# A change to a kernel

A Trainium2 kernel in Tile. Each change is traced through the code before it is run; then its result is given, and at the end why.

## The inputs

From the reference program:

~~~python
D_MODEL = 1024
BATCH = 1
SEQ = 512
DEPTH = 2
A_PATTERNS = ((128, 1), (512, 4), (2048, 16))
A_GROUPS = 3
A_HEADS = 8
A_HEAD_DIM = 64
A_WIDTH = A_HEADS * A_HEAD_DIM
A_BLOCK = 128
M_HEADS = 16
M_Q_LORA = 256
M_KV_LORA = 128
M_NOPE = 64
M_ROPE = 32
M_V = 64
M_WIDTH = M_HEADS * M_V
ROPE_THETA = 10000.0
Q_BLOCK = 128
REL_BUCKETS = 32
REL_MAX_DIST = 2048
N_BIAS_HEADS = A_GROUPS * A_HEADS
EPS = 1e-6
NEG_INF = -1e30
SPLIT_SIZES = (3 * A_GROUPS * A_WIDTH, A_WIDTH, M_Q_LORA, M_KV_LORA, M_ROPE, M_WIDTH, 2 * D_MODEL)
D_IN = sum(SPLIT_SIZES)
SPLIT_IDX = tuple(sum(SPLIT_SIZES[:i + 1]) for i in range(len(SPLIT_SIZES) - 1))
kernel_name = 'hybrid_dilated_mla_gated_block'
_drawn_inputs = setup_inputs
def setup_inputs(seed: int = 0) -> dict:
    key = jax.random.key(seed)
    ks = jax.random.split(key, 16)
    n = jax.random.normal
    f32 = jnp.float32
    x = n(ks[0], (BATCH, SEQ, D_MODEL), f32)
    c = n(ks[1], (BATCH, D_MODEL), f32)
    positions = jnp.broadcast_to(jnp.arange(SEQ, dtype=jnp.int32)[None], (BATCH, SEQ))
    w_ada = n(ks[2], (DEPTH, D_MODEL, 3 * D_MODEL), f32) * (0.5 * D_MODEL ** -0.5)
    b_ada = n(ks[3], (DEPTH, 3 * D_MODEL), f32) * 0.01
    norm_g = 1.0 + 0.01 * n(ks[4], (DEPTH, D_MODEL), f32)
    w_in = n(ks[5], (DEPTH, D_MODEL, D_IN), f32) * D_MODEL ** -0.5
    q_norm_g = 1.0 + 0.01 * n(ks[6], (DEPTH, M_Q_LORA), f32)
    w_uq = n(ks[7], (DEPTH, M_Q_LORA, M_HEADS * (M_NOPE + M_ROPE)), f32) * M_Q_LORA ** -0.5
    kv_norm_g = 1.0 + 0.01 * n(ks[8], (DEPTH, M_KV_LORA), f32)
    w_ukv = n(ks[9], (DEPTH, M_KV_LORA, M_HEADS * (M_NOPE + M_V)), f32) * M_KV_LORA ** -0.5
    w_out_a = n(ks[10], (DEPTH, A_WIDTH, D_MODEL), f32) * A_WIDTH ** -0.5
    w_out_b = n(ks[11], (DEPTH, M_WIDTH, D_MODEL), f32) * M_WIDTH ** -0.5
    w_o = n(ks[12], (DEPTH, D_MODEL, D_MODEL), f32) * D_MODEL ** -0.5
    rel_bias = n(ks[13], (REL_BUCKETS, N_BIAS_HEADS), f32) * 0.5
    final_norm_g = 1.0 + 0.01 * n(ks[14], (D_MODEL,), f32)
    return {'x': x, 'c': c, 'positions': positions, 'w_ada': w_ada, 'b_ada': b_ada, 'norm_g': norm_g,
            'w_in': w_in, 'q_norm_g': q_norm_g, 'w_uq': w_uq, 'kv_norm_g': kv_norm_g, 'w_ukv': w_ukv,
            'w_out_a': w_out_a, 'w_out_b': w_out_b, 'w_o': w_o, 'rel_bias': rel_bias, 'final_norm_g': final_norm_g}
def setup_inputs(seed=0):
    import zlib
    import numpy as np
    out = dict(_drawn_inputs(seed))
    spreads = {}
    factors = {'b_ada': 8.0,
     'norm_g': 8.0,
     'q_norm_g': 8.0,
     'w_uq': 2.794,
     'kv_norm_g': 8.0,
     'rel_bias': 4.104,
     'final_norm_g': 5.751}
    for name, (base, spread) in spreads.items():
        noise = np.random.default_rng([zlib.crc32(name.encode()), seed]).standard_normal(out[name].shape)
        drawn = base * np.exp(spread * noise) if base else spread * noise
        out[name] = __import__('jax').numpy.asarray(drawn.astype(out[name].dtype))
    for name, factor in factors.items():
        out[name] = (out[name] * factor).astype(out[name].dtype)
    return out
~~~

## The kernel

This version passes the check below. Parts that the changes do not touch are left out, as marked.

~~~python
import math
from contextlib import ExitStack
import numpy as np
import concourse.bass as bass
import concourse.tile as tile
from concourse import mybir
from concourse._compat import with_exitstack
F32 = mybir.dt.float32
F32R = mybir.dt.float32r
I32 = mybir.dt.int32
AF = mybir.ActivationFunctionType
ALU = mybir.AluOpType
D = 1024
S = 512
DEPTH = 2
NT = 4
KC = 8
REL_BUCKETS = 32
REL_MAX_DIST = 2048
EPS = 1e-6
NEG = -1e30
MAGIC = 12582912.0
SA = 0.125
COL_Q, COL_K, COL_V = 0, 1536, 3072
COL_AZ = 4608
COL_CQ = 5120
COL_CKV = 5376
COL_KR = 5504
COL_MZ = 5536
COL_GATE = 6560
UW = 384
BW = UW + 512
INV_FREQ = [float.fromhex(t) for t in (
# ... lines 34 to 37 left out
C_EYE, C_MASK, C_SEL, C_FREQ, C_SGN, C_W = 0, 128, 640, 768, 769, 770
def _t5_bucket(dist):
    exact = REL_BUCKETS // 2
    d = np.maximum(dist, 1).astype(np.float32)
    large = exact + (np.log(d / np.float32(exact)) / np.float32(math.log(REL_MAX_DIST / exact))
                     * np.float32(REL_BUCKETS - exact)).astype(np.int32)
    return np.where(dist < exact, dist, np.minimum(large, REL_BUCKETS - 1))
def _split12(v, n):
    out = []
    for _ in range(n - 1):
        m, e = math.frexp(v)
        p = math.ldexp(math.floor(m * 4096.0), e - 12)
        out.append(p)
        v -= p
    out.append(float(np.float32(v)))
    return out
# ... lines 54 to 80 left out
def f32(ap):
    return ap.bitcast(F32)
@with_exitstack
def trunk(ctx, tc, x, c, positions, w_ada, b_ada, norm_g, w_in, q_norm_g, w_uq, kv_norm_g, w_ukv,
          w_out_a, w_out_b, w_o, rel_bias, final_norm_g, cst, ohb, bmask, out):
    nc = tc.nc
    V, A, G, T = nc.vector, nc.scalar, nc.gpsimd, nc.tensor
    dma = nc.sync.dma_start
    cp = ctx.enter_context(tc.tile_pool(name="cp", bufs=1))
    sb = ctx.enter_context(tc.tile_pool(name="sb", bufs=1))
    dp = ctx.enter_context(tc.tile_pool(name="dp", bufs=1, space=bass.MemoryType.DRAM))
    ps = ctx.enter_context(tc.tile_pool(name="ps", bufs=1, space=bass.MemoryType.PSUM))
    BUFS = dict(hTh=8, hTl=8, stage=3, wh=3, wl=3, qh=3, ql=3, kh=3, kl=3, v=12, p=4, ph=4, pl=4,
                pth=4, ptl=4, y=12, zs=2, tmp=2, bias=3, acc=2, ahl=1)
    cnt = [0]
    def nm(s):
        cnt[0] += 1
        return f"{s}_{cnt[0]}"
    def t2(tag, dt=F32, shape=(128, 512)):
        return sb.tile(list(shape), dt, tag=tag, name=nm(tag), bufs=BUFS[tag])
    def small(shape, tag, bufs=2, dt=F32):
        return sb.tile(list(shape), dt, tag=tag, name=nm(tag), bufs=bufs)
    def bank(tag, dt=F32):
        return ps.tile([128, 512], dt, tag=tag, name=nm(tag), bufs=dict(pj=2, s=3, t=2, o=1)[tag])
    def mm(o, l, r, start, stop):
        T.matmul(o, l, r, start=start, stop=stop, skip_group_check=True)
    cs = cp.tile([128, C_W], F32, name="cs")
    dma(cs, cst)
    eye = cs[:, C_EYE:C_EYE + 128]
    mask = cs[:, C_MASK:C_MASK + 512]
    eye_r = cp.tile([128, 128], F32R, name="eye_r")
    V.tensor_copy(eye_r, eye)
    sel_r = cp.tile([64, 128], F32R, name="sel_r")
    V.tensor_copy(sel_r, cs[:64, C_SEL:C_SEL + 128])
    one_f = t2("acc", F32, (128, 128))
    V.memset(one_f, 1.0)
    one_r = cp.tile([128, 128], F32R, name="one_r")
    V.tensor_copy(one_r, one_f)
    one2 = one_r[:, 0:2]
    def col8(src, n):
        t = cp.tile([128, n], F32, name=nm("col"))
        dma(t, src.rearrange("(k p) -> p k", p=128))
        return t
    c_raw = col8(c[0], KC)
    cact = cp.tile([128, KC], F32, name="cact")
    A.activation(cact, c_raw, AF.Tanh, scale=0.5)
    V.tensor_scalar(cact, cact, 1.0, 0.5, ALU.add, ALU.mult)
    V.tensor_tensor(cact, cact, c_raw, ALU.mult)
    def split(dst_h, dst_l, src, lo=None):
        A.activation(dst_h, src, AF.Copy)
        (lo or G).tensor_tensor(dst_l, src, f32(dst_h), ALU.subtract)
    def load_w(src, nk, cols):
        st = sb.tile([128, 1024], F32, tag="stage", name=nm("stage"), bufs=BUFS["stage"])
        st = st[:, :nk * cols].rearrange("p (k c) -> p k c", k=nk)
        dma(st, src.rearrange("(k p) c -> p k c", p=128))
        return st
    def wpair(nk, cols):
        return tuple(sb.tile([128, 1024], F32R, tag=t, name=nm(t), bufs=BUFS[t])[:, :nk * cols]
                     .rearrange("p (k c) -> p k c", k=nk) for t in ("wh", "wl"))
    def wload(src, nk, cols):
        st = load_w(src, nk, cols)
        w = wpair(nk, cols)
        split(*w, st)
        return w
    def proj(o, w, rhs, nk, first=True):
        wh, wl = w
        for k in range(nk):
            xh, xl = rhs[k]
            mm(o, wh[:, k, :], xh, first and k == 0, False)
            mm(o, wl[:, k, :], xh, False, False)
            mm(o, wh[:, k, :], xl, False, k == nk - 1)
    def ada_cols(l, c0, width, dst):
        st = load_w(w_ada[l][:, c0:c0 + width], KC, width)
        acc = t2("acc", F32, (128, width))
        G.memset(acc[:, :width], 0.0)
        dma(acc[0:1, :width], b_ada[l:l + 1, c0:c0 + width])
        for k in range(KC):
            V.scalar_tensor_tensor(acc[:, :width], st[:, k, :], cact[:, k:k + 1], acc[:, :width], ALU.mult, ALU.add)
        hl = t2("ahl", F32R, (128, 2 * width))
        split(hl[:, :width], hl[:, width:2 * width], acc[:, :width])
        pj = bank("pj")
        n = width // 128
        for i in range(n):
            mm(pj[:, 2 * i:2 * i + 2], hl[:, 128 * i:128 * i + 128], one2, i == 0, False)
            mm(pj[:, 2 * i:2 * i + 2], hl[:, width + 128 * i:width + 128 * i + 128], one2, False, True)
        V.tensor_copy(dst, pj[:, :2 * n].rearrange("p (n t) -> p n t", t=2)[:, :, 0])
    def rsqrt(v, n):
        vh = small([128, n], "rs_vh")
        V.tensor_scalar(vh, v, -0.5, None, ALU.mult)
        iy = small([128, n], "rs_i", dt=I32)
        V.tensor_scalar(iy, v.bitcast(I32), 1, None, ALU.arith_shift_right)
        y = small([128, n], "rs_y")
        V.tensor_scalar(y.bitcast(I32), iy, -1.0, float(0x5f3759df), ALU.mult, ALU.add)
        t = small([128, n], "rs_t")
        for _ in range(4):
            V.tensor_tensor(t, y, y, ALU.mult)
            V.tensor_tensor(t, t, vh, ALU.mult)
            V.scalar_tensor_tensor(y, t, 1.5, y, ALU.add, ALU.mult)
        return y
    def mean_sq_bc(tiles_groups, denoms):
        st = bank("pj")
        first = True
        ng = len(tiles_groups)
        for g, tiles in enumerate(tiles_groups):
# ... lines 185 to 202 left out
        for g in range(ng):
            bc = bank("pj")
            dh, dl = t2("ph", F32R), t2("pl", F32R)
            for t in range(NT):
# ... lines 207 to 211 left out
                mm(bc[:, sl_], one_r, dl[:, sl_], False, True)
            res.append(bc)
        return res
    def make_h(xT, Ac, Bc):
        bc, = mean_sq_bc([xT], [D])
        res = []
        for k in range(KC):
            u = t2("p")
            V.tensor_tensor(u, xT[k], bc, ALU.mult)
            hh, hl = t2("hTh", F32R), t2("hTl", F32R)
            A.activation(hh, u, AF.Identity, scale=Ac[:, k:k + 1], bias=Bc[:, k:k + 1])
            V.tensor_scalar(u, u, Ac[:, k:k + 1], Bc[:, k:k + 1], ALU.mult, ALU.add)
            G.tensor_tensor(hl, u, f32(hh), ALU.subtract)
            res.append((hh, hl))
        return res
    def ada_AB(l):
        ng = col8(norm_g[l], KC)
        Ac = cp.tile([128, KC], F32, name=nm("Ac"))
        Bc = cp.tile([128, KC], F32, name=nm("Bc"))
        for i in range(KC):
            ada_cols(l, 128 * i, 128, Bc[:, i:i + 1])
            ada_cols(l, D + 128 * i, 128, Ac[:, i:i + 1])
        V.scalar_tensor_tensor(Ac, Ac, 1.0, ng, ALU.add, ALU.mult)
        return Ac, Bc
    def ada_gate(l):
        Gc = cp.tile([128, KC], F32, name=nm("Gc"))
        for i in range(KC):
            ada_cols(l, 2 * D + 128 * i, 128, Gc[:, i:i + 1])
        V.tensor_scalar(Gc, Gc, 0.25, None, ALU.mult)
        return Gc
    AB0 = ada_AB(0)
    xT = [t2("y") for _ in range(KC)]
    for t in range(NT):
        xs = sb.tile([128, 1024], F32, tag="stage", name=nm("stage"), bufs=BUFS["stage"])
        dma(xs, x[0, 128 * t:128 * t + 128, :])
        xh, xl = (a[:, 0, :] for a in wpair(1, D))
        split(xh, xl, xs)
        for k4 in range(2):
            pj = bank("pj")
            for i in range(4):
                k = 4 * k4 + i
                mm(pj[:, 128 * i:128 * i + 128], xh[:, 128 * k:128 * k + 128], eye_r, i == 0, False)
                mm(pj[:, 128 * i:128 * i + 128], xl[:, 128 * k:128 * k + 128], eye_r, False, True)
            for i in range(4):
                e = V.tensor_copy if i % 2 else A.copy
                e(xT[4 * k4 + i][:, 128 * t:128 * t + 128], pj[:, 128 * i:128 * i + 128])
    bvec = dp.tile([24, BW], F32, name="bvec")
    btile = dp.tile([8, 128, 512], F32, name="btile")
    def build_bias():
        oh = sb.tile([128, 1024], F32, tag="stage", name=nm("stage"), bufs=BUFS["stage"])[:REL_BUCKETS, :BW]
        bm = sb.tile([128, 1024], F32, tag="stage", name=nm("stage"), bufs=BUFS["stage"])[:24, :BW]
        dma(oh, ohb)
        dma(bm, bmask)
        rb = cp.tile([REL_BUCKETS, 24], F32, name="rb")
        dma(rb, rel_bias)
        V.tensor_scalar(rb, rb, 1.0 / SA, None, ALU.mult)
        for c0 in range(0, BW, 512):
            n = min(512, BW - c0)
            pj = bank("pj")
            mm(pj[:24, :n], rb, oh[:, c0:c0 + n], True, True)
            V.tensor_tensor(bm[:, c0:c0 + n], bm[:, c0:c0 + n], pj[:24, :n], ALU.add)
        dma(bvec, bm)
        bv = bvec[:, :]
        for pq in range(4):
            src = bass.AP(tensor=bv.tensor, offset=bv.offset + 127 - pq, ap=[[BW, 8], [-4, 32], [1, 256]])
            dma(btile[:, 32 * pq:32 * pq + 32, 0:256], src)
        for g in (1, 2):
            src = bass.AP(tensor=bv.tensor, offset=bv.offset + 8 * g * BW + UW + 256 * (g - 1) + 127,
                          ap=[[BW, 8], [-1, 128], [1, 128]])
            dma(btile[:, :, 128 + 128 * g:256 + 128 * g], src)
    build_bias()
    TQe = cp.tile([128, 512], F32, name="TQe")
    TQo = cp.tile([128, 512], F32, name="TQo")
    def build_rope():
        pi_ = t2("tmp", I32)
        dma(pi_[:64, :], positions[0:1, :].to_broadcast([64, S]))
        pos = t2("zs")[:64, :]
        V.tensor_copy(pos, pi_[:64, :])
        fr = cs[:64, C_FREQ:C_FREQ + 1]
        r = t2("tmp")[:64, :]
        G.tensor_scalar(r, pos, fr, None, ALU.mult)
        e = t2("zs")[:64, :]
        k = t2("p")[:64, :]
        u = t2("p")[:64, :]
        big = _split12(2.0 * math.pi * 2048.0, 4)
        two = _split12(2.0 * math.pi, 4)
        G.memset(e, 0.0)
        for period, parts in ((2.0 * math.pi * 2048.0, big), (2.0 * math.pi, two)):
            G.tensor_scalar(k, r, 1.0 / period, None, ALU.mult)
            G.tensor_scalar(k, k, MAGIC, None, ALU.add)
            G.tensor_scalar(k, k, -MAGIC, None, ALU.add)
            for i, pt in enumerate(parts):
                G.tensor_scalar(u, k, -pt, None, ALU.mult)
                dst = r if i < 2 else e
                G.tensor_tensor(dst, dst, u, ALU.add)
        G.tensor_tensor(r, r, e, ALU.add)
        ab = t2("p")[:64, :]
        A.activation(ab[:32, :], r[:32, :], AF.Abs)
        V.tensor_scalar(ab[:32, :], ab[:32, :], -1.0, math.pi / 2, ALU.mult, ALU.add)
        lim = 3.1415925
        V.tensor_scalar(ab[32:64, :], r[32:64, :], lim, -lim, ALU.min, ALU.max)
        A.activation(TQo[:64, :], ab, AF.Sin, scale=cs[:64, C_SGN:C_SGN + 1])
        G.memset(TQo[64:128, :], 1.0)
        G.memset(TQe[0:64, :], 1.0)
        V.tensor_copy(TQe[64:128, :], TQo[0:64, :])
    build_rope()
    xd = dp.tile([KC, 128, 512], F32, name="xd")
    def perm(ap, p):
        return ap.rearrange("d (t q a) -> d q t a", t=4, q=4)[:, p]
    def phase(ap, p):
        return ap.rearrange("d (i q) -> d q i", q=4)[:, p]
    def layer(l, xT, Ac, Bc, hooks):
        w = w_in[l]
        for k in range(KC):
            dma(xd[k], xT[k])
        hT = make_h(xT, Ac, Bc)
        xT.clear()
        def proj_tiles(col, cols, use):
            for i in range(cols // 128):
                wt = wload(w[:, col + 128 * i:col + 128 * i + 128], KC, 128)
                pj = bank("pj")
                proj(pj, wt, hT, KC)
                use(i, pj)
        def zgate(col):
            out_ = []
            def use(i, pj):
                z = t2("zs")
                A.activation(z, pj, AF.Tanh, scale=0.5)
                V.scalar_tensor_tensor(z, z, 1.0, pj, ALU.add, ALU.mult)
                out_.append(z)
            proj_tiles(col, 256, use)
            return out_
        def a_qk(j):
            res = []
            for g in range(3):
                pair = []
                for nm_, base in (("q", COL_Q), ("k", COL_K)):
                    col = base + 512 * g + 128 * j
                    wt = wload(w[:, col:col + 128], KC, 128)
                    pj = bank("pj")
                    proj(pj, wt, hT, KC)
                    h, lo = t2(nm_ + "h", F32R), t2(nm_ + "l", F32R)
                    src, dh, dl = pj, h, lo
                    if g > 0:
                        src = pj.rearrange("d (i q) -> d q i", q=4)
                        dh, dl = (a.rearrange("d (q i) -> d q i", q=4) for a in (h, lo))
                    elif nm_ == "q":
                        src = pj.rearrange("d (t a q) -> d t q a", t=4, q=4)
                        dh, dl = (a.rearrange("d (t q a) -> d t q a", t=4, q=4) for a in (h, lo))
                    A.activation(dh, src, AF.Copy)
                    V.tensor_tensor(dl, src, f32(dh), ALU.subtract)
                    pair.append((h, lo))
                res.append(pair)
            return res
        def v_evac(pj, n):
            v = t2("v", F32R)
            src = pj[:, :64 * n].rearrange("p (i e c) -> p i e c", e=2, c=64)
            b = v[:, :128 * n]
            hi = bass.AP(tensor=b.tensor, offset=b.offset, ap=[list(b.ap[0]), [256, n // 2], [192, 2], [1, 64]])
            lo0 = b[:, 64:128 * n]
            lo = bass.AP(tensor=b.tensor, offset=lo0.offset, ap=[list(b.ap[0]), [256, n // 2], [64, 2], [1, 64]])
            A.activation(hi, src, AF.Copy)
            V.tensor_tensor(lo, src, f32(hi), ALU.subtract)
            return v
        def a_v(half):
            res = []
            for g in range(3):
                col = COL_V + 512 * g + 256 * half
                ws = [wload(w[512 * i:512 * i + 512, col:col + 256], 4, 256) for i in range(2)]
                vt = []
                for t in range(NT):
                    pj = bank("pj")
                    o = pj[:, :256]
                    for k in range(KC):
                        xh, xl = hT[k]
                        wh, wl = ws[k // 4]
                        if g == 0:
                            ah, al = xh[:, 128 * t:128 * t + 128], xl[:, 128 * t:128 * t + 128]
                        else:
                            ah, al = phase(xh, t), phase(xl, t)
                        mm(o, ah, wh[:, k % 4, :], k == 0, False)
                        mm(o, al, wh[:, k % 4, :], False, False)
                        mm(o, ah, wl[:, k % 4, :], False, k == KC - 1)
                    vt.append(v_evac(pj, 4))
                res.append(vt)
            return res
        G0_BLOCKS = ((1, 0, 0, 256), (2, 0, 256, 256), (3, 1, 0, 256), (0, 1, 256, 128))
        def a_scores(j, e, qk, stat):
            r0 = slice(64 * e, 64 * e + 64)
            bt = t2("bias")
            dma(bt, btile[2 * j + e])
            m0, l0, m12, l12 = stat
            pieces = []
            def scores(o, g, qsl, ksl):
                (qh, ql), (kh, kl) = qk[g]
                mm(o, qsl(qh)[r0], ksl(kh)[r0], True, False)
                mm(o, qsl(qh)[r0], ksl(kl)[r0], False, False)
                mm(o, qsl(ql)[r0], ksl(kh)[r0], False, True)
            x0 = small([128, 4], "x0")
            x12 = small([128, 2, 4], "x12")
            nm0, nm12 = m0[:, e, :], m12[:, :, e, :]
            sp = [bank("s"), bank("s")]
            pp = [t2("p"), t2("p")]
            for qb, pc, c0, n in G0_BLOCKS:
                o = sp[pc][:, c0:c0 + n]
                k0 = 128 * (qb - 1) if n == 256 else 0
                scores(o, 0, lambda a: a[:, 128 * qb:128 * qb + 128], lambda a: a[:, k0:k0 + n])
                V.tensor_tensor_reduce(pp[pc][:, c0:c0 + n], o, bt[:, 256 - n:256], 1.0, -3e38,
                                       ALU.add, ALU.max, x0[:, qb:qb + 1])
            V.tensor_scalar(nm0, x0, -SA, None, ALU.mult)
            for qb, pc, c0, n in G0_BLOCKS:
                A.activation(pp[pc][:, c0:c0 + n], pp[pc][:, c0:c0 + n], AF.Exp, bias=nm0[:, qb:qb + 1],
                             scale=SA, accum_out=l0[:, e, qb:qb + 1])
            for g in (1, 2):
                o = bank("s")
                pt = t2("p")
                pp.append(pt)
                for p in range(4):
                    sl = slice(128 * p, 128 * p + 128)
                    scores(o[:, sl], g, lambda a: a[:, sl], lambda a: a[:, sl])
                    V.tensor_tensor_reduce(pt[:, sl], o[:, sl], bt[:, 128 + 128 * g:256 + 128 * g], 1.0, -3e38,
                                           ALU.add, ALU.max, x12[:, g - 1, p:p + 1])
                V.tensor_scalar(nm12[:, g - 1, :], x12[:, g - 1, :], -SA, None, ALU.mult)
                for p in range(4):
                    sl = slice(128 * p, 128 * p + 128)
                    A.activation(pt[:, sl], pt[:, sl], AF.Exp, bias=nm12[:, g - 1, p:p + 1],
                                 scale=SA, accum_out=l12[:, g - 1, e, p:p + 1])
            return pp
        def swap_blocks(dst, src, ns):
            for qb in range(4):
                for p in range(4):
                    G.tensor_copy(dst[32 * p:32 * p + 32, 0:ns, qb], src[32 * qb:32 * qb + 32, 0:ns, p])
        def a_factors(stat, e):
# ... lines 445 to 458 left out
            M = small([128, 4], "M")
# ... lines 460 to 464 left out
            L = small([128, 2, 4], "L")
# ... lines 466 to 479 left out
        evac_flip = [0]
        def evac(dst, src):
            evac_flip[0] ^= 1
            if evac_flip[0]:
                A.activation(dst, f32(src), AF.Copy)
            else:
                V.tensor_copy(dst, f32(src))
        def scaled_split(p, blocks):
            h, lo = t2("ph", F32R), t2("pl", F32R)
            for c0, n, f in blocks:
                sl = slice(c0, c0 + n)
                A.activation(h[:, sl], p[:, sl], AF.Copy, scale=f)
                V.scalar_tensor_tensor(lo[:, sl], p[:, sl], f, f32(h[:, sl]), ALU.mult, ALU.subtract)
            return h, lo
        def transposed(srcs):
            res = []
            n = 128 * len(srcs)
            for i, tag in enumerate(("pth", "ptl")):
                tp = bank("t", F32R)
                for b, s in enumerate(srcs):
                    T.transpose(tp[:, 128 * b:128 * b + 128], s[i], eye_r)
                pt = t2(tag, F32R)
                evac(pt[:, :n], tp[:, :n])
                res.append(pt)
            return res
        def cols(hl, c0):
            return tuple(a[:, c0:c0 + 128] for a in hl)
        def a_pv(e, pp, f0, f12, vt, hh):
            o = bank("o")
            vs = slice(128 * hh, 128 * hh + 128)
            def pv(osl, vtile, ptiles, c0, n, first, last):
                mm(osl, vtile[:, vs], ptiles[0][:, c0:c0 + n], first, False)
                mm(osl, vtile[:, vs], ptiles[1][:, c0:c0 + n], False, last)
            h0 = [scaled_split(pp[pc], [(c0, n, f0[:, qb:qb + 1]) for qb, pc_, c0, n in G0_BLOCKS if pc_ == pc])
                  for pc in range(2)]
            own = {0: cols(h0[1], 256), 1: cols(h0[0], 128), 2: cols(h0[0], 384), 3: cols(h0[1], 128)}
            prev = {1: cols(h0[0], 0), 2: cols(h0[0], 256), 3: cols(h0[1], 0)}
            pa = transposed([own[0], prev[1], own[1], prev[2]])
            pv(o[:, 0:256], vt[0][0], pa, 0, 256, True, False)
            pv(o[:, 128:384], vt[0][1], pa, 256, 256, False, False)
            pb = transposed([own[2], prev[3], own[3]])
            pv(o[:, 256:512], vt[0][2], pb, 0, 256, False, False)
            pv(o[:, 384:512], vt[0][3], pb, 256, 128, False, False)
            for g in (1, 2):
                hl = scaled_split(pp[1 + g], [(128 * p, 128, f12[:, g - 1, p:p + 1]) for p in range(4)])
                pt = transposed([cols(hl, 128 * p) for p in range(4)])
                for p in range(4):
                    pv(perm(o, p), vt[g][p], pt, 128 * p, 128, False, g == 2 and p == 3)
            return o
        def o_evac(y, e, o, tmp, reorder=False):
            d, s = (slice(0, 64), slice(64, 128)) if e == 0 else (slice(64, 128), slice(0, 64))
            A.activation(tmp[d, :], o[s, :], AF.Copy)
            ya_, yb, yc = y[d, :], o[d, :], tmp[d, :]
            if reorder:
                ya_ = ya_.rearrange("d (t a q) -> d t q a", t=4, q=4)
                yb, yc = (a.rearrange("d (t q a) -> d t q a", t=4, q=4) for a in (yb, yc))
            V.tensor_tensor(ya_, yb, yc, ALU.add)
        ya = []
        def a_attn(j, qk, vt, z):
            stat = (small([128, 2, 4], "m0"), small([128, 2, 4], "l0"),
                    small([128, 2, 2, 4], "m12"), small([128, 2, 2, 4], "l12"))
            y = t2("y")
            tmp = t2("tmp")
            for e in range(2):
                pp = a_scores(j, e, qk, stat)
                f0, f12 = a_factors(stat, e)
                o = a_pv(e, pp, f0, f12, vt, 2 * (j % 2) + e)
                o_evac(y, e, o, tmp, True)
            G.tensor_tensor(y, y, z, ALU.mult)
            ya.append(y)
        qk = a_qk(0)
        vt = a_v(0)
        z = zgate(COL_AZ)
        for j in range(4):
            nqk = a_qk(j + 1) if j < 3 else None
            a_attn(j, qk, vt, z[j % 2])
            if j == 1:
                vt = a_v(1)
                z = zgate(COL_AZ + 256)
            qk = nqk
            hooks(f"a{j}")
        lat = []
        def lat_use(i, pj):
            t = t2("v")
            V.tensor_copy(t, pj)
            lat.append(t)
        proj_tiles(COL_CQ, 256, lat_use)
        proj_tiles(COL_CKV, 128, lat_use)
        gq = small([128, 2], "gq")
        dma(gq, q_norm_g[l].rearrange("(k p) -> p k", p=128))
        gkv = small([128, 1], "gkv")
        dma(gkv, kv_norm_g[l].rearrange("(k p) -> p k", p=128))
        bcs = mean_sq_bc([lat[0:2], lat[2:3]], [256, 128])
        latr = []
        for i in range(3):
            u = lat[i]
            V.scalar_tensor_tensor(u, u, gq[:, i:i + 1] if i < 2 else gkv, bcs[0 if i < 2 else 1], ALU.mult, ALU.mult)
            h, lo = t2("v", F32R), t2("v", F32R)
            split(h, lo, u)
            latr.append((h, lo))
        cqT, ckvT = latr[:2], latr[2:]
        st = load_w(w[:, COL_KR:COL_KR + 32], KC, 32)
        kwh, kwl = wpair(KC, 64)
        for d0, s0, n in ((0, 0, 32), (32, 16, 16), (48, 0, 16)):
            split(kwh[:, :, d0:d0 + n], kwl[:, :, d0:d0 + n], st[:, :, s0:s0 + n])
        pj = bank("pj")
        proj(pj[:64, :], (kwh, kwl), hT, KC)
        tk = t2("p")
        V.tensor_tensor(tk[:64, :], pj[:64, :], TQo[:64, :], ALU.mult)
        th, tl = t2("ph", F32R), t2("pl", F32R)
        split(th[:64, :], tl[:64, :], tk[:64, :])
        pj = bank("pj")
        mm(pj, sel_r, th[:64, :], True, False)
        mm(pj, sel_r, tl[:64, :], False, True)
        K = [(t2("kh", F32R), t2("kl", F32R)) for _ in range(2)]
        for e in range(2):
            d = slice(64, 128) if e == 0 else slice(0, 64)
            A.activation(K[e][0][d, :], pj[d, :], AF.Copy)
            V.tensor_tensor(K[e][1][d, :], pj[d, :], f32(K[e][0][d, :]), ALU.subtract)
        def m_weights(q):
            st = load_w(w_uq[l][:, 384 * q:384 * q + 384], 2, 384)
            uh, ul = (a[:, 0, :] for a in wpair(1, 1024))
            for k in range(2):
                sv = st[:, k, :].rearrange("p (i e c) -> p i e c", e=2, c=96)
                def put(off, pstep, s0, n):
                    dst = []
                    for ut in (uh, ul):
                        b = ut[:, 512 * k + off:]
                        dst.append(bass.AP(tensor=b.tensor, offset=b.offset, ap=[list(b.ap[0]), [256, 2], [pstep, 2], [1, n]]))
                    split(dst[0], dst[1], sv[:, :, :, s0:s0 + n])
                put(0, 192, 0, 64)
                put(64, 64, 64, 32)
                put(96, 64, 80, 16)
                put(112, 64, 64, 16)
            st2 = load_w(w_ukv[l][:, 512 * q:512 * q + 512], 1, 512)
            kh, kl = t2("bias", F32R), t2("bias", F32R)
            split(*(a.rearrange("p (s h c) -> p h s c", s=2, c=64) for a in (kh, kl)),
                  st2[:, 0, :].rearrange("p (h s c) -> p h s c", s=2, c=64))
            return uh, ul, kh, kl
        def m_v(kh, kl):
            vts = []
            ch, cl = ckvT[0]
            vh, vl = kh[:, 256:512], kl[:, 256:512]
            for t in range(NT):
                sl = slice(128 * t, 128 * t + 128)
                pj = bank("pj")
                o = pj[:, :256]
                mm(o, ch[:, sl], vh, True, False)
                mm(o, cl[:, sl], vh, False, False)
                mm(o, ch[:, sl], vl, False, True)
                vts.append(v_evac(pj, 4))
            return vts
        def m_k(i, kh, kl):
            ch, cl = ckvT[0]
            wh, wl = kh[:, 128 * i:128 * i + 128], kl[:, 128 * i:128 * i + 128]
            pj = bank("pj")
            mm(pj, wh, ch, True, False)
            mm(pj, wl, ch, False, False)
            mm(pj, wh, cl, False, True)
            for e in range(2):
                d = slice(0, 64) if e == 0 else slice(64, 128)
                A.activation(K[e][0][d, :], pj[d, :], AF.Copy)
                V.tensor_tensor(K[e][1][d, :], pj[d, :], f32(K[e][0][d, :]), ALU.subtract)
        def m_q(i, e, uh, ul):
            c0 = 256 * i + 128 * e
            pj = bank("pj")
            for k in range(2):
                xh, xl = cqT[k]
                a, b = uh[:, 512 * k + c0:512 * k + c0 + 128], ul[:, 512 * k + c0:512 * k + c0 + 128]
                mm(pj, a, xh, k == 0, False)
                mm(pj, b, xh, False, False)
                mm(pj, a, xl, False, k == 1)
            tq = t2("tmp")
            V.tensor_tensor(tq, pj, (TQe, TQo)[e], ALU.mult)
            h, lo = t2("qh", F32R), t2("ql", F32R)
            split(h, lo, tq)
            return h, lo
        MS = float(np.float32(96.0 ** -0.5))
        def m_head(e, q, vts, hh):
            qh, ql = q
            kh, kl = K[e]
            m = small([128, 4], "mm")
            ls = small([128, 4], "ml_")
            nms = small([128, 4], "mn_")
            pts = []
            for qb in range(4):
                n = 128 * qb + 128
                o = bank("s")
                qs = slice(128 * qb, 128 * qb + 128)
                mm(o[:, :n], qh[:, qs], kh[:, :n], True, False)
                mm(o[:, :n], qh[:, qs], kl[:, :n], False, False)
                mm(o[:, :n], ql[:, qs], kh[:, :n], False, True)
                pt = t2("p")
                V.tensor_tensor_reduce(pt[:, :n], o[:, :n], mask[:, 512 - n:512], 1.0, -3e38, ALU.add, ALU.max,
                                       m[:, qb:qb + 1])
                V.tensor_scalar(nms[:, qb:qb + 1], m[:, qb:qb + 1], -MS, None, ALU.mult)
                A.activation(pt[:, :n], pt[:, :n], AF.Exp, bias=nms[:, qb:qb + 1], scale=MS,
                             accum_out=ls[:, qb:qb + 1])
                pts.append(pt)
            V.reciprocal(ls, ls)
            hls = [scaled_split(pts[qb], [(0, 128 * qb + 128, ls[:, qb:qb + 1])]) for qb in range(4)]
            o = bank("o")
            vs = slice(128 * hh, 128 * hh + 128)
            for kb in range(4):
                n = 512 - 128 * kb
                pt = transposed([cols(hls[qb], 128 * kb) for qb in range(kb, 4)])
                mm(o[:, 128 * kb:], vts[kb][:, vs], pt[0][:, :n], kb == 0, False)
                mm(o[:, 128 * kb:], vts[kb][:, vs], pt[1][:, :n], False, kb == 3)
            return o
        ym = []
        for q in range(4):
            uh, ul, kh, kl = m_weights(q)
            vts = m_v(kh, kl)
            z = zgate(COL_MZ + 256 * q)
            for i in range(2):
                m_k(i, kh, kl)
                y = t2("y")
                tmp = t2("tmp")
                for e in range(2):
                    qt = m_q(i, e, uh, ul)
                    o = m_head(e, qt, vts, 2 * i + e)
                    o_evac(y, e, o, tmp)
                G.tensor_tensor(y, y, z[i], ALU.mult)
                ym.append(y)
            hooks(f"m{q}")
        tags = ["v"] * 12 + ["qh"] * 3 + ["ql"] * 3 + ["kh"] * 3 + ["kl"] * 3
        yr = []
        for i, y in enumerate(ya + ym):
            h, lo = t2(tags[2 * i], F32R), t2(tags[2 * i + 1], F32R)
            split(h, lo, y)
            yr.append((h, lo))
        yar, ymr = yr[:4], yr[4:]
        mr = []
        mtags = ["pth", "ptl"] * 4 + ["ph", "pl"] * 4
        for c2 in range(4):
            parts = []
            for gcol, wv, yv, tag in ((COL_GATE, w_out_a, yar, "zs"), (COL_GATE + D, w_out_b, ymr, "tmp")):
                gs = []
                for i in range(2):
                    col = 256 * c2 + 128 * i
                    pj = bank("pj")
                    proj(pj, wload(w[:, gcol + col:gcol + col + 128], KC, 128), hT, KC)
                    g = t2(tag)
                    A.activation(g, pj, AF.Tanh, scale=0.5)
                    pj = bank("pj")
                    proj(pj, wload(wv[l][:, col:col + 128], len(yv), 128), yv, len(yv))
                    V.scalar_tensor_tensor(g, g, 1.0, pj, ALU.add, ALU.mult)
                    gs.append(g)
                parts.append(gs)
            for i in range(2):
                G.tensor_tensor(parts[0][i], parts[0][i], parts[1][i], ALU.add)
                ct = 2 * c2 + i
                h, lo = t2(mtags[2 * ct], F32R), t2(mtags[2 * ct + 1], F32R)
                split(h, lo, parts[0][i])
                mr.append((h, lo))
        xn = []
        Gc = hooks("gate")
        for ct in range(KC):
            xo = t2("bias")
            dma(xo, xd[ct])
            pj = bank("pj")
            proj(pj, wload(w_o[l][:, 128 * ct:128 * ct + 128], KC, 128), mr, KC)
            xt = t2("y")
            V.scalar_tensor_tensor(xt, pj, Gc[:, ct:ct + 1], xo, ALU.mult, ALU.add)
            xn.append(xt)
        return xn
    ABs = {0: AB0}
    gates = {}
    for l in range(DEPTH):
        def hooks(where, l=l):
            if where == "a1":
                gates[l] = ada_gate(l)
            if where == "m1" and l + 1 < DEPTH:
                ABs[l + 1] = ada_AB(l + 1)
            if where == "gate":
                return gates[l]
        xT = layer(l, xT, ABs[l][0], ABs[l][1], hooks)
# ... lines 757 to 760 left out
    for k in range(KC):
        u = t2("p")
        V.scalar_tensor_tensor(u, xT[k], gf[:, k:k + 1], bc, ALU.mult, ALU.mult)
        h, lo = t2("hTh", F32R), t2("hTl", F32R)
        split(h, lo, u)
        us.append((h, lo))
    for t in range(NT):
        for k4 in range(2):
            pj = bank("pj")
            for i in range(4):
                h, lo = us[4 * k4 + i]
                o = pj[:, 128 * i:128 * i + 128]
                mm(o, h[:, 128 * t:128 * t + 128], eye_r, i == 0, False)
                mm(o, lo[:, 128 * t:128 * t + 128], eye_r, False, True)
            ot = t2("v")
            V.tensor_copy(ot, pj)
            dma(out[0, 128 * t:128 * t + 128, 512 * k4:512 * k4 + 512], ot)
NAMES = ("x", "c", "positions", "w_ada", "b_ada", "norm_g", "w_in", "q_norm_g", "w_uq", "kv_norm_g", "w_ukv",
         "w_out_a", "w_out_b", "w_o", "rel_bias", "final_norm_g")
def kernel(**inputs):
    import concourse.bacc as bacc
# ... lines 782 to 786 left out
    args = [nc.dram_tensor(f"in_{n}", a.shape, mybir.dt.from_np(a.dtype), kind="ExternalInput").ap()
            for n, a in feeds.items()]
    out = nc.dram_tensor("out_0", (1, S, D), F32, kind="ExternalOutput").ap()
# ... lines 790 to 794 left out
~~~

## The check

Each version is built for the chip and then run in the instruction-level simulator with its race detector on. The run must end, and the outputs must be finite and agree with the reference within bounds. A version can fail by a data race, a semaphore race, a deadlock, NaN or inf, wrong values, a read of memory that it has not written, or a refusal by the build. The simulator fills memory that was never written with NaN and refuses most reads of bytes that still belong to an earlier tile. Tile gives a tile its slot at its first write; tiles of one tag take their slots in the order in which the code first writes them, while other ready work may be reordered; a deadlock over slots is found when the kernel is built.

## Change 1, to the kernel above

~~~diff
--- before.py
+++ after.py
@@ -90,8 +90,8 @@
     sb = ctx.enter_context(tc.tile_pool(name="sb", bufs=1))
     dp = ctx.enter_context(tc.tile_pool(name="dp", bufs=1, space=bass.MemoryType.DRAM))
     ps = ctx.enter_context(tc.tile_pool(name="ps", bufs=1, space=bass.MemoryType.PSUM))
-    BUFS = dict(hTh=8, hTl=8, stage=3, wh=3, wl=3, qh=3, ql=3, kh=3, kl=3, v=12, p=4, ph=4, pl=4,
-                pth=4, ptl=4, y=12, zs=2, tmp=2, bias=3, acc=2, ahl=1)
+    BUFS = dict(hTh=8, hTl=8, stage=3, wh=3, wl=3, qh=4, ql=4, kh=4, kl=4, v=12, lat=6, p=8, ph=4, pl=4,
+                pth=3, ptl=3, zs=2, tmp=2, bias=3, acc=2, ahl=1)
     cnt = [0]
     def nm(s):
         cnt[0] += 1
@@ -126,6 +126,9 @@
     A.activation(cact, c_raw, AF.Tanh, scale=0.5)
     V.tensor_scalar(cact, cact, 1.0, 0.5, ALU.add, ALU.mult)
     V.tensor_tensor(cact, cact, c_raw, ALU.mult)
+    chl = cp.tile([128, KC, 2], F32R, name="chl")
+    A.activation(chl[:, :, 0], cact, AF.Copy)
+    V.tensor_tensor(chl[:, :, 1], cact, f32(chl[:, :, 0]), ALU.subtract)
     def split(dst_h, dst_l, src, lo=None):
         A.activation(dst_h, src, AF.Copy)
         (lo or G).tensor_tensor(dst_l, src, f32(dst_h), ALU.subtract)
@@ -149,21 +152,28 @@
             mm(o, wh[:, k, :], xh, first and k == 0, False)
             mm(o, wl[:, k, :], xh, False, False)
             mm(o, wh[:, k, :], xl, False, k == nk - 1)
-    def ada_cols(l, c0, width, dst):
-        st = load_w(w_ada[l][:, c0:c0 + width], KC, width)
-        acc = t2("acc", F32, (128, width))
-        G.memset(acc[:, :width], 0.0)
-        dma(acc[0:1, :width], b_ada[l:l + 1, c0:c0 + width])
-        for k in range(KC):
-            V.scalar_tensor_tensor(acc[:, :width], st[:, k, :], cact[:, k:k + 1], acc[:, :width], ALU.mult, ALU.add)
-        hl = t2("ahl", F32R, (128, 2 * width))
-        split(hl[:, :width], hl[:, width:2 * width], acc[:, :width])
+    def ada_cols(l, c0, dst, bcol, on_pe=False):
+        st = load_w(w_ada[l][:, c0:c0 + 128], KC, 128)
         pj = bank("pj")
-        n = width // 128
-        for i in range(n):
-            mm(pj[:, 2 * i:2 * i + 2], hl[:, 128 * i:128 * i + 128], one2, i == 0, False)
-            mm(pj[:, 2 * i:2 * i + 2], hl[:, width + 128 * i:width + 128 * i + 128], one2, False, True)
-        V.tensor_copy(dst, pj[:, :2 * n].rearrange("p (n t) -> p n t", t=2)[:, :, 0])
+        if on_pe:
+            wh, wl = wpair(KC, 128)
+            split(wh, wl, st)
+            for k in range(KC):
+                mm(pj[:, 0:2], wh[:, k, :], chl[:, k, :], k == 0, False)
+                mm(pj[:, 0:2], wl[:, k, :], chl[:, k, :], False, k == KC - 1)
+            t = small([128, 2], "adt")
+            V.tensor_copy(t, pj[:, 0:2])
+            V.scalar_tensor_tensor(dst, t[:, 0:1], t[:, 1:2], bcol, ALU.add, ALU.add)
+            return
+        acc = t2("acc", F32, (128, 128))
+        V.tensor_scalar(acc, st[:, 0, :], cact[:, 0:1], None, ALU.mult)
+        for k in range(1, KC):
+            V.scalar_tensor_tensor(acc, st[:, k, :], cact[:, k:k + 1], acc, ALU.mult, ALU.add)
+        hl = t2("ahl", F32R, (128, 256))
+        split(hl[:, :128], hl[:, 128:], acc)
+        mm(pj[:, 0:2], hl[:, :128], one2, True, False)
+        mm(pj[:, 0:2], hl[:, 128:], one2, False, True)
+        V.tensor_tensor(dst, pj[:, 0:1], bcol, ALU.add)
     def rsqrt(v, n):
         vh = small([128, n], "rs_vh")
         V.tensor_scalar(vh, v, -0.5, None, ALU.mult)
@@ -224,23 +234,25 @@
             G.tensor_tensor(hl, u, f32(hh), ALU.subtract)
             res.append((hh, hl))
         return res
-    def ada_AB(l):
+    def ada_AB(l, first=False):
         ng = col8(norm_g[l], KC)
+        bs = col8(b_ada[l][0:2 * D], 2 * KC)
         Ac = cp.tile([128, KC], F32, name=nm("Ac"))
         Bc = cp.tile([128, KC], F32, name=nm("Bc"))
         for i in range(KC):
-            ada_cols(l, 128 * i, 128, Bc[:, i:i + 1])
-            ada_cols(l, D + 128 * i, 128, Ac[:, i:i + 1])
-        V.scalar_tensor_tensor(Ac, Ac, 1.0, ng, ALU.add, ALU.mult)
+            ada_cols(l, D + 128 * i, Ac[:, i:i + 1], bs[:, KC + i:KC + i + 1])
+            V.scalar_tensor_tensor(Ac[:, i:i + 1], Ac[:, i:i + 1], 1.0, ng[:, i:i + 1], ALU.add, ALU.mult)
+            ada_cols(l, 128 * i, Bc[:, i:i + 1], bs[:, i:i + 1], on_pe=first)
         return Ac, Bc
     def ada_gate(l):
         Gc = cp.tile([128, KC], F32, name=nm("Gc"))
+        bs = col8(b_ada[l][2 * D:], KC)
         for i in range(KC):
-            ada_cols(l, 2 * D + 128 * i, 128, Gc[:, i:i + 1])
+            ada_cols(l, 2 * D + 128 * i, Gc[:, i:i + 1], bs[:, i:i + 1])
         V.tensor_scalar(Gc, Gc, 0.25, None, ALU.mult)
         return Gc
-    AB0 = ada_AB(0)
-    xT = [t2("y") for _ in range(KC)]
+    XTAGS = ["qh", "ql", "kh", "kl"] * 2
+    xT = [t2(t) for t in XTAGS]
     for t in range(NT):
         xs = sb.tile([128, 1024], F32, tag="stage", name=nm("stage"), bufs=BUFS["stage"])
         dma(xs, x[0, 128 * t:128 * t + 128, :])
@@ -255,6 +267,7 @@
             for i in range(4):
                 e = V.tensor_copy if i % 2 else A.copy
                 e(xT[4 * k4 + i][:, 128 * t:128 * t + 128], pj[:, 128 * i:128 * i + 128])
+    AB0 = ada_AB(0, True)
     bvec = dp.tile([24, BW], F32, name="bvec")
     btile = dp.tile([8, 128, 512], F32, name="btile")
     def build_bias():
@@ -316,6 +329,7 @@
         V.tensor_copy(TQe[64:128, :], TQo[0:64, :])
     build_rope()
     xd = dp.tile([KC, 128, 512], F32, name="xd")
+    yd = dp.tile([12, 128, 512], F32, name="yd")
     def perm(ap, p):
         return ap.rearrange("d (t q a) -> d q t a", t=4, q=4)[:, p]
     def phase(ap, p):
@@ -534,11 +548,10 @@
                 ya_ = ya_.rearrange("d (t a q) -> d t q a", t=4, q=4)
                 yb, yc = (a.rearrange("d (t q a) -> d t q a", t=4, q=4) for a in (yb, yc))
             V.tensor_tensor(ya_, yb, yc, ALU.add)
-        ya = []
         def a_attn(j, qk, vt, z):
             stat = (small([128, 2, 4], "m0"), small([128, 2, 4], "l0"),
                     small([128, 2, 2, 4], "m12"), small([128, 2, 2, 4], "l12"))
-            y = t2("y")
+            y = t2("tmp")
             tmp = t2("tmp")
             for e in range(2):
                 pp = a_scores(j, e, qk, stat)
@@ -546,21 +559,21 @@
                 o = a_pv(e, pp, f0, f12, vt, 2 * (j % 2) + e)
                 o_evac(y, e, o, tmp, True)
             G.tensor_tensor(y, y, z, ALU.mult)
-            ya.append(y)
+            dma(yd[j], y)
         qk = a_qk(0)
         vt = a_v(0)
         z = zgate(COL_AZ)
         for j in range(4):
-            nqk = a_qk(j + 1) if j < 3 else None
             a_attn(j, qk, vt, z[j % 2])
+            if j < 3:
+                qk = a_qk(j + 1)
             if j == 1:
                 vt = a_v(1)
                 z = zgate(COL_AZ + 256)
-            qk = nqk
             hooks(f"a{j}")
         lat = []
         def lat_use(i, pj):
-            t = t2("v")
+            t = t2("p")
             V.tensor_copy(t, pj)
             lat.append(t)
         proj_tiles(COL_CQ, 256, lat_use)
@@ -574,7 +587,7 @@
         for i in range(3):
             u = lat[i]
             V.scalar_tensor_tensor(u, u, gq[:, i:i + 1] if i < 2 else gkv, bcs[0 if i < 2 else 1], ALU.mult, ALU.mult)
-            h, lo = t2("v", F32R), t2("v", F32R)
+            h, lo = t2("lat", F32R), t2("lat", F32R)
             split(h, lo, u)
             latr.append((h, lo))
         cqT, ckvT = latr[:2], latr[2:]
@@ -591,9 +604,9 @@
         pj = bank("pj")
         mm(pj, sel_r, th[:64, :], True, False)
         mm(pj, sel_r, tl[:64, :], False, True)
-        K = [(t2("kh", F32R), t2("kl", F32R)) for _ in range(2)]
-        for e in range(2):
-            d = slice(64, 128) if e == 0 else slice(0, 64)
+        K = [(t2("kh", F32R), t2("kl", F32R)) for _ in range(4)]
+        for e in range(4):
+            d = slice(64, 128) if e % 2 == 0 else slice(0, 64)
             A.activation(K[e][0][d, :], pj[d, :], AF.Copy)
             V.tensor_tensor(K[e][1][d, :], pj[d, :], f32(K[e][0][d, :]), ALU.subtract)
         def m_weights(q):
@@ -638,8 +651,9 @@
             mm(pj, wh, cl, False, True)
             for e in range(2):
                 d = slice(0, 64) if e == 0 else slice(64, 128)
-                A.activation(K[e][0][d, :], pj[d, :], AF.Copy)
-                V.tensor_tensor(K[e][1][d, :], pj[d, :], f32(K[e][0][d, :]), ALU.subtract)
+                kh_, kl_ = K[2 * i + e]
+                A.activation(kh_[d, :], pj[d, :], AF.Copy)
+                V.tensor_tensor(kl_[d, :], pj[d, :], f32(kh_[d, :]), ALU.subtract)
         def m_q(i, e, uh, ul):
             c0 = 256 * i + 128 * e
             pj = bank("pj")
@@ -654,63 +668,65 @@
             h, lo = t2("qh", F32R), t2("ql", F32R)
             split(h, lo, tq)
             return h, lo
+        M_BLOCKS = ((3, 0, 0), (2, 1, 0), (0, 1, 384), (1, 2, 0))
         MS = float(np.float32(96.0 ** -0.5))
-        def m_head(e, q, vts, hh):
+        def m_head(q, vts, hh):
             qh, ql = q
-            kh, kl = K[e]
+            kh, kl = K[hh]
             m = small([128, 4], "mm")
             ls = small([128, 4], "ml_")
             nms = small([128, 4], "mn_")
-            pts = []
-            for qb in range(4):
+            sp = [bank("s") for _ in range(3)]
+            pp = [t2("p") for _ in range(3)]
+            for qb, pc, c0 in M_BLOCKS:
                 n = 128 * qb + 128
-                o = bank("s")
+                o = sp[pc][:, c0:c0 + n]
                 qs = slice(128 * qb, 128 * qb + 128)
-                mm(o[:, :n], qh[:, qs], kh[:, :n], True, False)
-                mm(o[:, :n], qh[:, qs], kl[:, :n], False, False)
-                mm(o[:, :n], ql[:, qs], kh[:, :n], False, True)
-                pt = t2("p")
-                V.tensor_tensor_reduce(pt[:, :n], o[:, :n], mask[:, 512 - n:512], 1.0, -3e38, ALU.add, ALU.max,
-                                       m[:, qb:qb + 1])
+                mm(o, qh[:, qs], kh[:, :n], True, False)
+                mm(o, qh[:, qs], kl[:, :n], False, False)
+                mm(o, ql[:, qs], kh[:, :n], False, True)
+                pt = pp[pc][:, c0:c0 + n]
+                V.tensor_tensor_reduce(pt, o, mask[:, 512 - n:512], 1.0, -3e38, ALU.add, ALU.max, m[:, qb:qb + 1])
                 V.tensor_scalar(nms[:, qb:qb + 1], m[:, qb:qb + 1], -MS, None, ALU.mult)
-                A.activation(pt[:, :n], pt[:, :n], AF.Exp, bias=nms[:, qb:qb + 1], scale=MS,
-                             accum_out=ls[:, qb:qb + 1])
-                pts.append(pt)
+                A.activation(pt, pt, AF.Exp, bias=nms[:, qb:qb + 1], scale=MS, accum_out=ls[:, qb:qb + 1])
             V.reciprocal(ls, ls)
-            hls = [scaled_split(pts[qb], [(0, 128 * qb + 128, ls[:, qb:qb + 1])]) for qb in range(4)]
+            pcs = [scaled_split(pp[i], [(c0, 128 * qb + 128, ls[:, qb:qb + 1]) for qb, pc, c0 in M_BLOCKS if pc == i])
+                   for i in range(3)]
+            at = {qb: (pcs[pc], c0) for qb, pc, c0 in M_BLOCKS}
             o = bank("o")
             vs = slice(128 * hh, 128 * hh + 128)
             for kb in range(4):
                 n = 512 - 128 * kb
-                pt = transposed([cols(hls[qb], 128 * kb) for qb in range(kb, 4)])
+                pt = transposed([cols(at[qb][0], at[qb][1] + 128 * kb) for qb in range(kb, 4)])
                 mm(o[:, 128 * kb:], vts[kb][:, vs], pt[0][:, :n], kb == 0, False)
                 mm(o[:, 128 * kb:], vts[kb][:, vs], pt[1][:, :n], False, kb == 3)
             return o
-        ym = []
         for q in range(4):
             uh, ul, kh, kl = m_weights(q)
             vts = m_v(kh, kl)
             z = zgate(COL_MZ + 256 * q)
             for i in range(2):
                 m_k(i, kh, kl)
-                y = t2("y")
+                y = t2("tmp")
                 tmp = t2("tmp")
                 for e in range(2):
                     qt = m_q(i, e, uh, ul)
-                    o = m_head(e, qt, vts, 2 * i + e)
+                    o = m_head(qt, vts, 2 * i + e)
                     o_evac(y, e, o, tmp)
                 G.tensor_tensor(y, y, z[i], ALU.mult)
-                ym.append(y)
+                dma(yd[4 + 2 * q + i], y)
             hooks(f"m{q}")
-        tags = ["v"] * 12 + ["qh"] * 3 + ["ql"] * 3 + ["kh"] * 3 + ["kl"] * 3
+        tags = ["v"] * 12 + ["lat"] * 6 + ["qh", "ql", "kh", "kl"] + ["qh", "ql"]
         yr = []
-        for i, y in enumerate(ya + ym):
+        for i in range(12):
+            y = t2("p")
+            dma(y, yd[i])
             h, lo = t2(tags[2 * i], F32R), t2(tags[2 * i + 1], F32R)
             split(h, lo, y)
             yr.append((h, lo))
         yar, ymr = yr[:4], yr[4:]
         mr = []
-        mtags = ["pth", "ptl"] * 4 + ["ph", "pl"] * 4
+        mtags = ["pth", "ptl"] * 3 + ["ph", "pl"] * 4 + ["p"] * 2
         for c2 in range(4):
             parts = []
             for gcol, wv, yv, tag in ((COL_GATE, w_out_a, yar, "zs"), (COL_GATE + D, w_out_b, ymr, "tmp")):
@@ -739,7 +755,7 @@
             dma(xo, xd[ct])
             pj = bank("pj")
             proj(pj, wload(w_o[l][:, 128 * ct:128 * ct + 128], KC, 128), mr, KC)
-            xt = t2("y")
+            xt = t2(XTAGS[ct])
             V.scalar_tensor_tensor(xt, pj, Gc[:, ct:ct + 1], xo, ALU.mult, ALU.add)
             xn.append(xt)
         return xn
@@ -772,7 +788,7 @@
                 o = pj[:, 128 * i:128 * i + 128]
                 mm(o, h[:, 128 * t:128 * t + 128], eye_r, i == 0, False)
                 mm(o, lo[:, 128 * t:128 * t + 128], eye_r, False, True)
-            ot = t2("v")
+            ot = t2("p")
             V.tensor_copy(ot, pj)
             dma(out[0, 128 * t:128 * t + 128, 512 * k4:512 * k4 + 512], ot)
 NAMES = ("x", "c", "positions", "w_ada", "b_ada", "norm_g", "w_in", "q_norm_g", "w_uq", "kv_norm_g", "w_ukv",
~~~

### Trace

1. The hunks in order.
   - BUFS: q/k tags go from 3 to 4, `p` from 4 to 8, `pth`/`ptl` from 4 to 3. `lat=6` is new, `y` is removed, `tmp` stays at 2.
   - `chl` [128,8,2] F32R is added to `cp`.
   - `ada_cols` gets a PE branch with `pj`, `wh`, `wl` and `adt`. The bias now arrives as a column.
   - `ada_AB`/`ada_gate` load `bs`. `xT` takes q/k tags, and `AB0` is built after `xT`.
   - `yd` [12,128,512] is added in DRAM.
   - `a_attn` takes its `y` from `tmp` and stores it to `yd[j]`. `a_qk(j+1)` moves behind `a_attn(j)`.
   - Latents move to `p` and `lat`. `K` grows to four pairs.
   - `m_head` packs four blocks into three banks and three `p` tiles.
   - In the MLA loop `y` comes from `tmp` and is stored to `yd[4+2q+i]`.
   - The `yr` tiles reload through `p`. `mtags`, `xt` and `ot` change tags.

2. Space. 2 KiB slots before: 16 (hT) + 12 (q/k) + 12 (v) + 4 (p) + 8 + 8 + 12 (y) + 2 + 2 + 3 = 79. After: 16 + 16 + 12 + 6 + 8 + 8 (ph/pl) + 6 (pth/ptl) + 2 + 2 + 3 = 79, or 161,792 bytes. `stage`, `wh`, `wl` add 36,864, `acc` 1,024 and `ahl` 1,024, giving 200,704. The large constants (`cs` 3,080, `eye_r`, `sel_r`, `one_r` 1,536, `TQe`/`TQo` 4,096) add 8,712, for 209,416. The visible columns and small tiles add roughly 1.5 KiB before padding, of which the new part is 64 (`chl`) + 128 + 64 (`bs`) + 16 (`adt`) = 272 bytes. The Trainium skill's SBUF page gives about 208 KiB usable. The sum stays below that; the `rsqrt` tile widths depend on left-out lines in `mean_sq_bc`, but they are not changed here.

3. `ada_cols`, PE branch. For k=0, `mm(pj[:, 0:2], wh[:, 0, :], chl[:, 0, :], True, False)` writes two columns, hi and lo of the activation; `wl` adds to both. Trips k=3 and k=7 accumulate. `t[:, 0:1] + t[:, 1:2] + bcol` then gives the full product plus bias. Its operands are in SBUF, since `t` was copied out. In the other branch, `V.tensor_tensor(dst, pj[:, 0:1], bcol, ALU.add)` has one PSUM input, which the skill's PSUM page allows. Does `acc` keep stale bytes without the memset? `V.tensor_scalar(acc, st[:, 0, :], ...)` writes all 128 columns first, so no. `bs[:, KC+i]` holds b_ada[D+128i+p], matching the Ac columns.

4. `xT` in q/k tags. Eight tiles give two per tag of four slots. `a_qk(0)` wants three of each tag: two slots are free and the third waits for an `xT` tile. The last accesses to those are the store to `xd` and `make_h`, both ahead of `a_qk(0)` and independent of it. `a_qk(1)` has one free slot and waits for `a_attn(0)`, which needs nothing from it. That order drains.

5. `a_attn` with two `tmp` tiles. `o_evac` writes `tmp` first, by `A.activation(tmp[d, :], o[s, :], AF.Copy)`, then `y` by `V.tensor_tensor(ya_, yb, yc, ALU.add)`. At e=0 both slots are taken, at e=1 both tiles are reused, then `y*z` and `dma(yd[j], y)` finish. For j=1 the next `tmp` takes the slot freed by the old `tmp`, and the next `y` takes the one freed after the DMA. Nothing inside `a_attn` asks the tag for a third tile, so two suffice here.

6. Latents: three `p` tiles out of eight and six `lat` tiles out of six. `K` takes four `kh` and four `kl`. Its writes cover 64 partitions in the rope half, and `m_k` writes the other 64 with `K[2 * i + e]` for i=0,1 before the heads read them. Each pair is fully written before its first read.

7. MLA loop, tag `tmp`, q=0. The tiles made are `y = t2("tmp")` and `tmp = t2("tmp")` once per i, plus `tq = t2("tmp")` in `m_q` once per e. First writes for i=0:
   - e=0: `V.tensor_tensor(tq, pj, (TQe, TQo)[e], ALU.mult)` takes slot A. `split(h, lo, tq)` is the last reader, so A can be freed.
   - e=0: `o_evac` writes `tmp` and then `y`. With tq0 released, these hold both slots A and B.
   - e=1: `m_q` writes tq1, which needs a third slot.

8. Could `tmp` or `y` be released before tq1? Both objects are made outside the `for e in range(2)` loop. The e=1 call `o_evac(y, e, o, tmp)` writes the other 64 partitions of each, and `G.tensor_tensor(y, y, z[i], ALU.mult)` and the store follow for `y`. A tile's release depends on all its accessors, so the e=0 half does not free either one.

9. Could the e=1 `o_evac` run without tq1? It reads `o` from `m_head(qt, vts, 2 * i + e)`. That head multiplies `qh[:, qs]` and `ql[:, qs]`, which `split(h, lo, tq)` produced from tq1. So tq1 waits for a `tmp` slot, the slot waits for the e=1 `o_evac`, and the `o_evac` waits for tq1. The cycle is closed.

10. Could reordering help, with tq1 written before `tmp` and `y`? Tiles of one tag are first written in code order: tq0, tmp, y, tq1. Even an early tq1 would follow the two, which stay resident. The old code had only `tmp` and `tq` live in this tag, since `y` had twelve slots of its own; moving `y` raised the need to three while `tmp=2` was kept.

11. Remaining places. `m_head`: three `s` banks of three. Bank 1 holds block 2 in columns 0:384 and block 0 in 384:512. The second group's start clears bits in the bank but leaves the finished data of the first, and Tile orders the Vector read against the PE write. `cols(at[0][0], 384)` picks block 0 correctly at kb=0. `scaled_split` uses three of four `ph`/`pl`.

12. `mtags` has 6 + 8 + 2 = 16 entries, and `pth`/`ptl` with three slots fit. `tags` has 12 + 6 + 4 + 2 = 24 entries, with at most two tiles in a q/k tag. Stores to `yd` precede the reloads and Tile tracks that DRAM tile. `xt` in `XTAGS` takes two of four slots per tag, after or beside the `yr` tiles. No second cycle appears here.

13. Weighing. Part of `_consts`, `a_factors`, `kernel` and `mean_sq_bc` is left out, and none of it touches the count in tag `tmp` between the two heads of a pair. No data fault found comes earlier, and the space sum holds. The slot cycle at q=0, i=0, e=1 in layer 0 arises on every schedule. The forecast is a deadlock over the `tmp` slots, found while the kernel is built.

Verdict before the run: it deadlocks (chance of passing: 3 in 100).

### Result

The version deadlocked.

~~~text
DeadlockException: Deadlock detected!
Tile wh_1111_5744 (needed by I-5746, InstActivation from kernel.py::133) is waiting for a slot of tag 'wh' of pool 'sb' (bufs=3); all of that tag's slots are held by wh_1092_5656, wh_1106_5710, wh_918_5046.
Tile pj_1055_5536 (needed by I-5537, InstMatmult from kernel.py::106) is waiting for a slot of tag 'pj' of pool 'ps' (bufs=2); all of that tag's slots are held by pj_1019_5420, pj_980_5292.
Tile ahl_1276_6301 (needed by I-6302, InstActivation from kernel.py::133) is waiting for a slot of tag 'ahl' of pool 'sb' (bufs=1); all of that tag's slots are held by ahl_1272_6282.
Tile tmp_981_5299 (needed by I-5300, InstTensorTensor from kernel.py::667) is waiting for a slot of tag 'tmp' of pool 'sb' (bufs=2); all of that tag's slots are held by tmp_942_5174, tmp_943_5175.
Tile acc_1283_6329 (needed by I-6330, InstTensorScalarPtr from kernel.py::169) is waiting for a slot of tag 'acc' of pool 'sb' (bufs=2); all of that tag's slots are held by acc_1275_6292, acc_1279_6310.
Tile stage_1289_6363 (needed by I-6364, InstDMACopy from kernel.py::138) is waiting for a slot of tag 'stage' of pool 'sb' (bufs=3); all of that tag's slots are held by stage_1110_5742, stage_1281_6326, stage_1285_6344.
If the tiles on a line above must be live at the same time, raise bufs= for their tag or give some of them another tag.
  line 806, in kernel: with tile.TileContext(nc) as tc:
~~~

## Trying a fix

Steps 7 to 10 already found this fault: tmp_981_5299 is `tq` of the e=1 head, needed by the InstTensorTensor at line 667, and tmp_942_5174 and tmp_943_5175 are the pair's `y` and `tmp`, which hold both slots (bufs=2). The repair moves `tq` to tag `p`.

~~~diff
--- before.py
+++ after.py
@@ -664,5 +664,5 @@
                 mm(pj, b, xh, False, False)
                 mm(pj, a, xl, False, k == 1)
-            tq = t2("tmp")
+            tq = t2("p")
             V.tensor_tensor(tq, pj, (TQe, TQo)[e], ALU.mult)
             h, lo = t2("qh", F32R), t2("ql", F32R)
~~~

With `tq` in `p`, only `y` and `tmp` use tag `tmp` in the MLA loop, so two slots suffice. `p` has eight: a head takes three, and `tq` is free after `split`, so two heads overlap in eight. The space total stays as it was, whereas `tmp=3` would add 2,048 bytes to a nearly full sum. The remaining risk is a second fault hidden behind the deadlock, in the `yd` reloads or the tags at the layer's end. Chance of passing: 87 in 100.

The patched version passed the check.

The pass confirms that the `tmp` cycle was the only deadlock and that `p` has room for `tq`. It leaves untested whether `tmp=3` would have fit, and the patched version was not run on a chip. The patch cures the fault and adds no wait beyond slot reuse. It gives up one of the eight `p` slots while a `tq` is live.

## Why change 1 failed

The deciding rule comes from the message: a tag must give as many slots as it has tiles that must be live together. In the original kernel `y` had its own tag of 12, so `tmp` and one `tq` fitted the two slots.

The build stops while the instructions are being ordered, so no program exists and nothing reaches a chip.

The trace in hindsight. Steps 7 to 9 decided it, and step 10 rightly closed the reordering escape. Recounted: 79 slots of 2 KiB on each side, 209,416 bytes with the large constants, 272 new small bytes, 16 `mtags` entries and 24 `tags` entries. The space sum in step 2 leans on left-out lines for the `rsqrt` widths; the pass agrees with it, since the patch changes no buffer count. The waiting `tq` belongs to q=0, i=0: `nm` numbers the tiles in code order, `pj_1019` fits the first `m_q` of i=1 right after this head, and `wh_1092` fits the next `m_weights` with no `ada_AB` tiles before it, as there would be after q=1. The packed `m_head` of step 11 and the `yd` reloads of step 12, which the deadlock kept from running, ran unchanged in the patched version and passed.

To carry over. When a change moves a long-lived tile onto a tag shared with a per-iteration temporary, count the tiles of that tag still unfinished at each later first write in the tag, such as that of the second inner trip here, including those made in called helpers, and compare with `bufs`. If all slots are taken, the build deadlocks only when none of their holders can be released without the tile that waits; otherwise the tile only waits.
